# A change to a kernel

A Trainium2 kernel in Tile. Each change is traced through the code before it is run; then its result is given, and at the end why.

## The inputs

From the reference program:

~~~python
D_MODEL = 1024
BATCH = 1
SEQ = 2048
DEPTH = 1
CHUNK = 64
Q_BLOCK = 128
DIFF_HEADS = 4
DIFF_HEAD_DIM = 64
DIFF_V_DIM = 2 * DIFF_HEAD_DIM
DIFF_WIDTH = DIFF_HEADS * DIFF_V_DIM
RET_HEADS = 4
RET_KEY_DIM = 64
RET_V_DIM = 128
RET_WIDTH = RET_HEADS * RET_V_DIM
MIX_WIDTH = DIFF_WIDTH + RET_WIDTH
D_FF = 2816
CONV_WIDTH = 3
EPS = 1e-6
IN_SPLIT = (DIFF_HEADS * 2 * DIFF_HEAD_DIM, DIFF_HEADS * 2 * DIFF_HEAD_DIM, DIFF_WIDTH,
            RET_HEADS * RET_KEY_DIM, RET_HEADS * RET_KEY_DIM, RET_WIDTH, RET_WIDTH)
IN_WIDTH = sum(IN_SPLIT)
kernel_name = "hymba_style_diffattn_retention_convffn"
_first_inputs = setup_inputs
_narrow_inputs = setup_inputs
_drawn_inputs = setup_inputs
def setup_inputs(seed: int = 0) -> dict:
    key = jax.random.key(seed)
    ks = jax.random.split(key, 20)
    nrm = lambda k, shape, s: jax.random.normal(k, shape, jnp.float32) * s
    L = DEPTH
    return {
        "x": nrm(ks[0], (BATCH, SEQ, D_MODEL), 1.0),
        "norm_mix_g": 1.0 + nrm(ks[1], (L, D_MODEL), 0.02),
        "w_in": nrm(ks[2], (L, D_MODEL, IN_WIDTH), D_MODEL ** -0.5),
        "lambda_q1": nrm(ks[3], (L, DIFF_HEAD_DIM), 0.1),
        "lambda_k1": nrm(ks[4], (L, DIFF_HEAD_DIM), 0.1),
        "lambda_q2": nrm(ks[5], (L, DIFF_HEAD_DIM), 0.1),
        "lambda_k2": nrm(ks[6], (L, DIFF_HEAD_DIM), 0.1),
        "diff_subln_g": 1.0 + nrm(ks[7], (L, DIFF_V_DIM), 0.02),
        "ret_gn_g": 1.0 + nrm(ks[8], (L, RET_WIDTH), 0.02),
        "w_out": nrm(ks[9], (L, MIX_WIDTH, D_MODEL), MIX_WIDTH ** -0.5),
        "norm_ffn_g": 1.0 + nrm(ks[10], (L, D_MODEL), 0.02),
        "w_up": nrm(ks[11], (L, D_MODEL, 2 * D_FF), D_MODEL ** -0.5),
        "conv_w": nrm(ks[12], (L, CONV_WIDTH, D_FF), CONV_WIDTH ** -0.5),
        "conv_b": nrm(ks[13], (L, D_FF), 0.02),
        "w_down": nrm(ks[14], (L, D_FF, D_MODEL), D_FF ** -0.5),
        "final_norm_g": 1.0 + nrm(ks[15], (D_MODEL,), 0.02),
    }
def setup_inputs(seed=0):
    import zlib
    import numpy as np
    out = dict(_first_inputs(seed))
    spreads = {}
    factors = {'lambda_q1': 3.863,
     'lambda_k1': 2.802,
     'lambda_q2': 8.0,
     'diff_subln_g': 5.207,
     'ret_gn_g': 7.732,
     'norm_ffn_g': 4.268,
     'conv_b': 6.111,
     'final_norm_g': 2.862}
    for name, (base, spread) in spreads.items():
        noise = np.random.default_rng([zlib.crc32(name.encode()), seed]).standard_normal(out[name].shape)
        drawn = base * np.exp(spread * noise) if base else spread * noise
        out[name] = __import__('jax').numpy.asarray(drawn.astype(out[name].dtype))
    for name, factor in factors.items():
        out[name] = (out[name] * factor).astype(out[name].dtype)
    return out
def setup_inputs(seed=0):
    out = dict(_narrow_inputs(seed))
    wider = {'lambda_q2': 11.7, 'diff_subln_g': 3.31, 'ret_gn_g': 3.36, 'final_norm_g': 3.22}
    for name, times in wider.items():
        mean = out[name].mean()
        out[name] = (mean + times * (out[name] - mean)).astype(out[name].dtype)
    return out
def setup_inputs(seed=0):
    import zlib
    import numpy as np
    out = dict(_drawn_inputs(seed))
    spreads = {}
    factors = {'lambda_q2': 8.0}
    for name, (base, spread) in spreads.items():
        noise = np.random.default_rng([zlib.crc32(name.encode()), seed]).standard_normal(out[name].shape)
        drawn = base * np.exp(spread * noise) if base else spread * noise
        out[name] = __import__('jax').numpy.asarray(drawn.astype(out[name].dtype))
    for name, factor in factors.items():
        out[name] = (out[name] * factor).astype(out[name].dtype)
    return out
~~~

## The kernel

This version passes the check below. Parts that the changes do not touch are left out, as marked.

~~~python
import math
from contextlib import ExitStack
import concourse.bass as bass
import concourse.tile as tile
from concourse import mybir
from concourse.masks import make_identity
from concourse._compat import with_exitstack
F32 = mybir.dt.float32
F32R = mybir.dt.float32r
AF = mybir.ActivationFunctionType
ALU = mybir.AluOpType
PSUM = bass.MemoryType.PSUM
DRAM = bass.MemoryType.DRAM
P = 128
S = 2048
D = 1024
KD = D // P
W = 512
NTG = S // W
DFF = 2816
NC_FF = DFF // P
H = 4
HALF = 1024
EPS = 1e-6
SLOPE = [2.0 ** (-8.0 * (h + 1) / H) for h in range(H)]
LAM_INIT = 0.8 - 0.6 * math.exp(-0.3 * 0)
P0_SHIFT = 11.0 * math.log(2.0)
BIG = 1.0e30
SQ_CLAMP = 2.0 ** 64 - 2.0 ** 40
SQ_SCALE = 2.0 ** -20
SUM_LIMIT = (2.0 ** 128 - 2.0 ** 105) * SQ_SCALE * SQ_SCALE
def f32(ap):
    return ap.bitcast(F32)
@with_exitstack
def block_kernel(ctx: ExitStack, tc: tile.TileContext, x, norm_mix_g, w_in, lq1, lk1, lq2, lk2,
# ... lines 36 to 42 left out
    dram = ctx.enter_context(tc.tile_pool(name="dram", bufs=1, space=DRAM))
    const = ctx.enter_context(tc.tile_pool(name="const", bufs=1))
    small = ctx.enter_context(tc.tile_pool(name="small", bufs=4))
    qk_s = [[dram.tile([2, P, S], F32, name=f"qk_s{t}_{h}") for h in range(H)] for t in range(2)]
    v_s = [dram.tile([2, S, P], F32, name=f"v_s{h}") for h in range(H)]
    rqk_s = [[dram.tile([P, S], F32, name=f"rqk_s{t}_{p}") for p in range(2)] for t in range(2)]
    rv_s = dram.tile([S, W], F32, name="rv_s")
    rg_s = dram.tile([S, W], F32, name="rg_s")
    o_s = [dram.tile([2, P, S], F32, name=f"o_s{h}") for h in range(2 * H)]
    x1_s = [dram.tile([P, D], F32, name=f"x1_s{j}") for j in range(S // P)]
    ident = const.tile([P, P], F32, name="ident")
    make_identity(nc, ident)
    ones = const.tile([P, P], F32, name="ones")
    nc.vector.memset(ones, 1.0)
    sqone = const.tile([P, 1], F32, name="sqone")
    nc.vector.memset(sqone, SQ_SCALE * SQ_SCALE)
    mhalf = const.tile([P, 8], F32, name="mhalf")
    nc.vector.memset(mhalf, -0.5)
    mone = const.tile([P, 1], F32, name="mone")
    nc.vector.memset(mone, -1.0)
    NV = 2 * KD + 4 * NC_FF + 1
    vecs = const.tile([P, NV], F32, name="vecs")
    def turn_vectors(pool, n):
        v_ps = pool.tile([P, W], F32, name="px")
        nc.tensor.transpose(out=v_ps[:, :P], in_=rows, identity=ident)
        nc.vector.tensor_copy(out=vecs[:, n], in_=v_ps[:, n])
    gmix, gffn = vecs[:, 0:KD], vecs[:, KD:2 * KD]
    cb = vecs[:, 2 * KD:2 * KD + NC_FF]
    cw = vecs[:, 2 * KD + NC_FF:2 * KD + 4 * NC_FF].rearrange("p (j c) -> p j c", j=3)
    def rstd_of(ss, n, scale):
        r = small.tile([P, 8], F32, name="rstd", bufs=4)[:, :n]
        nc.gpsimd.tensor_scalar(out=r, in0=ss, scalar1=scale, scalar2=EPS, op0=ALU.mult, op1=ALU.add)
        nc.gpsimd.tensor_tensor(out=r, in0=r, in1=mhalf[:, :n], op=ALU.pow)
        return r
    def norm_tile(xt, pool):
        ss = small.tile([P, 2], F32, name="ss", bufs=8)
        for j in range(2):
            junk = pool.tile([P, W], F32, name="junk", bufs=1)
            nc.scalar.activation(out=junk, in_=xt[:, j * W:(j + 1) * W], func=AF.Square, accum_out=ss[:, j:j + 1])
        nc.gpsimd.tensor_tensor(out=ss[:, 0:1], in0=ss[:, 0:1], in1=ss[:, 1:2], op=ALU.add)
        return rstd_of(ss[:, 0:1], 1, 1.0 / D)
    def transpose_steps(xts, g, hi, lo, psum):
        def step(k):
            ps = psum.tile([P, W], F32, name="px")
            for t in range(4):
                nc.tensor.transpose(out=ps[:, t * P:(t + 1) * P], in_=xts[t][:, k * P:(k + 1) * P], identity=ident)
            nc.scalar.activation(out=hi[:, k, :], in_=ps, func=AF.Identity, scale=g[:, k:k + 1])
            nc.vector.scalar_tensor_tensor(out=lo[:, k, :], in0=ps, scalar=g[:, k:k + 1], in1=f32(hi[:, k, :]),
                                           op0=ALU.mult, op1=ALU.subtract)
        return [(0.44, lambda k=k: step(k)) for k in range(KD)]
    def split(hi, lo, raw, eng=None):
        nc.scalar.copy(out=hi, in_=raw)
        (eng or nc.gpsimd).tensor_tensor(out=lo, in0=raw, in1=f32(hi), op=ALU.subtract)
    def mm3(ps, sh, sl, mh, ml, start, stop):
        nc.tensor.matmul(out=ps, lhsT=sh, rhs=mh, start=start, stop=False)
        nc.tensor.matmul(out=ps, lhsT=sh, rhs=ml, start=False, stop=False)
        nc.tensor.matmul(out=ps, lhsT=sl, rhs=mh, start=False, stop=stop)
    clock = [0.0]
    waiting = []
    class Later:
        def __init__(self, us, fn):
            self.at, self.fn = clock[0] + us, fn
            waiting.append(self)
        def now(self):
            if self.fn is not None:
                fn, self.fn = self.fn, None
                waiting.remove(self)
                fn()
    def issue(step):
        cost, fn = step
        fn()
        clock[0] += cost
        for w in list(waiting):
            if w.at <= clock[0]:
                w.now()
    def settle():
        while waiting:
            waiting[0].now()
    def run(steps):
        for step in steps:
            issue(step)
    def merge(*streams, soon=None, hold=None):
        total = [sum(c for c, _ in st) + 1e-9 for st in streams]
        if soon:
            total = [f * t for f, t in zip(soon, total)]
        done, at_, led = [0.0] * len(streams), [0] * len(streams), []
        while True:
            left_ = [n for n in range(len(streams)) if at_[n] < len(streams[n])]
            if not left_:
                return
            n = min(left_, key=lambda n: (done[n] + 0.5 * streams[n][at_[n]][0]) / total[n])
            traced = nc.cur_bb.bb.instructions
            start = len(traced)
            issue(streams[n][at_[n]])
            if hold is not None:
                pe = [i for i in traced[start:] if i.engine == mybir.EngineType.PE]
                if pe and n == 0:
                    led.append((clock[0], pe[-1]))
                elif pe and n == len(streams) - 1:
                    while len(led) > 1 and led[1][0] <= clock[0] - hold:
                        led.pop(0)
                    if led and led[0][0] <= clock[0] - hold:
                        tc.add_manual_dep(pe[0], led[0][1].name, mybir.DependencyInfo(
                            mybir.DependencyClass.NoSync, mybir.DependencyReason.DATA), reason="issue order")
            done[n] += streams[n][at_[n]][0]
            at_[n] += 1
    def weave(*streams):
        out_ = []
        total = [sum(c for c, _ in st) + 1e-9 for st in streams]
        done, at_ = [0.0] * len(streams), [0] * len(streams)
        while True:
            left_ = [n for n in range(len(streams)) if at_[n] < len(streams[n])]
            if not left_:
                return out_
            n = min(left_, key=lambda n: (done[n] + 0.5 * streams[n][at_[n]][0]) / total[n])
            out_.append(streams[n][at_[n]])
            done[n] += streams[n][at_[n]][0]
            at_[n] += 1
# ... lines 161 to 163 left out
    ps_m = stage_ctx.enter_context(tc.tile_pool(name="ps_m", bufs=2, space=PSUM, side="right"))
    ps_x = left.enter_context(tc.tile_pool(name="ps_x", bufs=2, space=PSUM))
    stage = stage_ctx.enter_context(tc.tile_pool(name="stage", bufs=4, side="right"))
    hA = right.enter_context(tc.tile_pool(name="hA", bufs=1, side="right"))
    wpool = right.enter_context(tc.tile_pool(name="w_in", bufs=9, side="right"))
    CW = 256
    def load_raw(g, q):
        raw = wpool.tile([P, 2, CW], F32, name="raw", bufs=3)
        nc.sync.dma_start(out=raw, in_=w_in[2 * q * P:2 * (q + 1) * P, g * CW:(g + 1) * CW]
                          .rearrange("(k p) c -> p k c", p=P))
        return raw
    def split_w(raws, g, k, eng):
        a = wpool.tile([P, CW], F32R, name="wh")
        b = wpool.tile([P, CW], F32R, name="wl")
        split(a, b, raws[k // 2][:, k % 2, :], eng)
        if k % 2 == 1 and len(raws) < KD // 2:
            raws.append(load_raw(g, len(raws)))
        return a, b
    def norm_load(tg, xp=None):
        xts = []
        for t in range(4):
            xt = (xp or stage).tile([P, D], F32, name="xt" if xp else "st")
            nc.sync.dma_start(out=xt, in_=x[(tg * 4 + t) * P:(tg * 4 + t + 1) * P, :])
            r = norm_tile(xt, stage)
            nc.vector.tensor_scalar(out=xt, in0=xt, scalar1=r, scalar2=None, op0=ALU.mult)
            xts.append(xt)
        return xts
    def norm_steps(tg, pool, hT, psum=None, xp=None):
        steps = []
        def begin():
            xts = norm_load(tg, xp)
            hi = pool.tile([P, KD, W], F32R, name="hh")
            lo = pool.tile([P, KD, W], F32R, name="hl")
            hT[tg] = (hi, lo)
            steps.extend(transpose_steps(xts, gmix, hi, lo, psum or ps_x))
        begin()
        return steps
    def norm_later(tg):
        d = []
        return [(0.01, lambda: d.extend(norm_steps(tg, hA, hT)))] + \
            [(0.44, lambda k=k: d[k][1]()) for k in range(KD)]
    def store_T(g, tg, c, ps):
        ts = slice(tg * W, (tg + 1) * W)
        st = stage.tile([P, D], F32R, name="st")
        if g >= 6:
            nc.scalar.activation(out=f32(st[:, :W]), in_=ps, func=AF.Identity, scale=1.0 if g == 6 else 0.125)
            nc.sync.dma_start(out=rqk_s[g - 6][c][:, ts], in_=f32(st[:, :W]))
        else:
            h = (g % 2) * 2 + c
            sc = -0.125 / SLOPE[h] if g < 2 else 1.0
            nc.scalar.activation(out=st[:, :W], in_=ps, func=AF.Identity, scale=sc)
            def low():
                nc.vector.scalar_tensor_tensor(out=st[:, W:], in0=ps, scalar=sc, in1=f32(st[:, :W]),
                                               op0=ALU.mult, op1=ALU.subtract)
                nc.sync.dma_start(out=qk_s[g // 2][h][:, :, ts].rearrange("l p t -> p l t"),
                                  in_=f32(st).rearrange("p (l t) -> p l t", l=2))
            Later(1.5, low)
    def store_N(g, tt, ps):
        rows = slice(tt * P, (tt + 1) * P)
        st = stage.tile([P, D], F32R, name="st")
        if g < 6:
            nc.scalar.activation(out=st[:, :CW], in_=ps, func=AF.Identity)
            def low():
                nc.vector.tensor_tensor(out=st[:, CW:2 * CW], in0=ps, in1=f32(st[:, :CW]), op=ALU.subtract)
                for j in range(2):
                    nc.sync.dma_start(out=v_s[2 * (g - 4) + j][:, rows, :].rearrange("l t e -> t l e"),
                                      in_=f32(st[:, :2 * CW]).rearrange("p (l h e) -> p l h e", l=2, h=2)[:, :, j, :])
            Later(1.0, low)
        else:
            if g < 10:
                nc.scalar.activation(out=f32(st[:, :CW]), in_=ps, func=AF.Identity)
            else:
                nc.scalar.activation(out=f32(st[:, :CW]), in_=ps, func=AF.Tanh, scale=0.5)
                nc.vector.scalar_tensor_tensor(out=f32(st[:, :CW]), in0=f32(st[:, :CW]), scalar=1.0, in1=ps,
                                               op0=ALU.add, op1=ALU.mult)
            nc.sync.dma_start(out=(rv_s if g < 10 else rg_s)[rows, (g % 2) * CW:(g % 2 + 1) * CW],
                              in_=f32(st[:, :CW]))
    def project_steps(hT, tgs, order, eng, w=None):
        steps = []
        cur = {"w": w, "next": [], "raw": None}
        def unit_steps(n, g, tg, sub, is_first, is_last):
            isT = g in (0, 1, 2, 3, 6, 7)
            def step(k):
                if n == 0 and is_first and k == 0 and cur["w"] is None:
                    raws = [load_raw(g, 0), load_raw(g, 1)]
                    cur["w"] = [split_w(raws, g, kk, eng) for kk in range(KD)]
                if is_first and k == 0 and n + 1 < len(order):
                    cur["raw"] = [load_raw(order[n + 1], 0), load_raw(order[n + 1], 1)]
                hh, hl = hT[tg]
                if k == 0:
                    cur["ps"] = ps_m.tile([P, W], F32, name="pm")
                wh, wl = cur["w"][k]
                if isT:
                    cs = slice(sub * P, (sub + 1) * P)
                    mm3(cur["ps"], wh[:, cs], wl[:, cs], hh[:, k, :], hl[:, k, :], k == 0, k == KD - 1)
                else:
                    hs = slice(sub * P, (sub + 1) * P)
                    mm3(cur["ps"][:, :CW], hh[:, k, hs], hl[:, k, hs], wh, wl, k == 0, k == KD - 1)
                if is_last and n + 1 < len(order):
                    cur["next"].append(split_w(cur["raw"], order[n + 1], k, eng))
                if k == KD - 1:
                    if isT:
                        store_T(g, tg, sub, cur["ps"])
                    else:
                        store_N(g, tg * 4 + sub, cur["ps"][:, :CW])
                    if is_last:
                        cur["w"], cur["next"] = cur["next"], []
            return [(0.65 if isT else 0.33, lambda k=k: step(k)) for k in range(KD)]
        for n, g in enumerate(order):
            units = [(tg, sub) for tg in tgs for sub in range(2 if g in (0, 1, 2, 3, 6, 7) else 4)]
            for u, (tg, sub) in enumerate(units):
                steps += unit_steps(n, g, tg, sub, u == 0, u == len(units) - 1)
        return steps
    tab = left.enter_context(tc.tile_pool(name="tab", bufs=1))
    rt = left.enter_context(tc.tile_pool(name="rt", bufs=1))
    kv = left.enter_context(tc.tile_pool(name="kv", bufs=2))
    hB_ctx = ExitStack()
    hB = hB_ctx.enter_context(tc.tile_pool(name="hB", bufs=1))
    ps_b = hB_ctx.enter_context(tc.tile_pool(name="ps_b", bufs=4, space=PSUM))
    hT = {}
    xn = hB_ctx.enter_context(tc.tile_pool(name="xn", bufs=5))
    scratch = xn.tile([P, D], F32, name="xt")
    rows = scratch[:, :P]
    nc.vector.memset(rows, 0.0)
    nc.scalar.dma_start(out=rows[0:KD, :], in_=norm_mix_g[0].rearrange("(k p) -> k p", p=P))
    steps0 = norm_steps(0, hA, hT, ps_b)
    turn_vectors(ps_b, slice(0, KD))
    raw0 = [load_raw(6, 0), load_raw(6, 1)]
    w0 = [split_w(raw0, 6, k, nc.vector) for k in range(KD)]
    run(steps0)
    B0 = project_steps(hT, [0, 1], [6, 7, 8, 9, 10, 11, 0, 1, 2, 3, 4, 5], nc.vector, w0)
    merge(norm_steps(1, hB, hT, ps_b, xn), B0[:2 * KD])
    B0 = B0[2 * KD:]
    run(B0[:6 * KD])
    B0 = B0[6 * KD:]
    o = KD
    for src, n in ((norm_ffn_g[0], KD), (conv_b[0], NC_FF), (conv_w[0], NC_FF), (conv_w[1], NC_FF),
                   (conv_w[2], NC_FF), (diff_subln_g[0], 1)):
        nc.sync.dma_start(out=rows[o:o + n, :], in_=src.rearrange("(k p) -> k p", p=P))
        o += n
    turn_vectors(ps_b, slice(KD, NV))
    gsub = const.tile([P, 1], F32, name="gsub")
    nc.gpsimd.tensor_scalar(out=gsub, in0=vecs[:, NV - 1:NV], scalar1=1.0 - LAM_INIT, scalar2=0.0,
                            op0=ALU.mult, op1=ALU.add)
    lam4 = scratch[:, P:P + 256].rearrange("p (j c) -> p j c", j=4)
    for j, l in enumerate((lq1, lk1, lq2, lk2)):
        nc.sync.dma_start(out=lam4[:, j, :], in_=l.broadcast_to([P, 64]))
    lprod = scratch[:, 384:512].rearrange("p (j c) -> p j c", j=2)
    lsum = small.tile([P, 2], F32, name="lsum", bufs=1)
    for j in range(2):
        nc.vector.tensor_tensor(out=lprod[:, j, :], in0=lam4[:, 2 * j, :], in1=lam4[:, 2 * j + 1, :], op=ALU.mult)
        nc.vector.tensor_reduce(out=lsum[:, j:j + 1], in_=lprod[:, j, :], axis=mybir.AxisListType.X, op=ALU.add)
    lexp = small.tile([P, 2], F32, name="lexp", bufs=1)
    nc.scalar.activation(out=lexp, in_=lsum, func=AF.Exp)
    neglam = const.tile([P, 1], F32, name="neglam")
    nc.vector.tensor_tensor(out=neglam, in0=lexp[:, 0:1], in1=lexp[:, 1:2], op=ALU.subtract)
    nc.vector.tensor_scalar(out=neglam, in0=neglam, scalar1=LAM_INIT, scalar2=-1.0,
                            op0=ALU.add, op1=ALU.mult)
    OFF = S - P
    dist = tab.tile([P, S], F32, name="dist")
    pin = tc.keep_in_program_order
    nc.gpsimd.iota(dist, pattern=[[1, S]], base=-OFF, channel_multiplier=-1, allow_small_or_imprecise_dtypes=True)
    pin(nc.scalar.activation(out=dist, in_=dist, func=AF.Abs))
    nc.gpsimd.memset(dist[0:64, OFF + 64:OFF + P], BIG)
    lg = [math.log1p(-2.0 ** (-5 - h)) for h in range(4)]
    ikq = xn.tile([P, D], F32, name="xt")[:, :P]
    nc.gpsimd.iota(ikq, pattern=[[1, P]], base=0, channel_multiplier=-1, allow_small_or_imprecise_dtypes=True)
    pin(nc.scalar.activation(out=ikq, in_=ikq, func=AF.Abs))
    irow = xn.tile([P, D], F32, name="xt")[:, :P]
    nc.gpsimd.iota(irow, pattern=[[1, P]], base=1, channel_multiplier=0, allow_small_or_imprecise_dtypes=True)
    icol = tab.tile([P, 1], F32, name="icol")
    nc.gpsimd.iota(icol, pattern=[[0, 1]], base=127, channel_multiplier=-1, allow_small_or_imprecise_dtypes=True)
    dtab = tab.tile([P, 2, 2, P], F32, name="dtab")
    qdec = tab.tile([P, 2, P], F32, name="qdec")
    kdec = tab.tile([P, 2, 2], F32, name="kdec")
# ... lines 339 to 346 left out
    gn = tab.tile([P, 2, 256], F32, name="gn")
    nc.sync.dma_start(out=gn.rearrange("p a b -> p (a b)"), in_=ret_gn_g.broadcast_to([P, W]))
    qbd = [tab.tile([P, 2, 2, P], F32, name=f"qbd{j}") for j in range(2)]
    for j in range(2):
        nc.gpsimd.memset(qbd[j], 0.0)
    gam = tab.tile([P, 2], F32, name="gam")
    state = [tab.tile([P, P], F32, name=f"state{p}") for p in range(2)]
# ... lines 354 to 361 left out
    ps_q = left.enter_context(tc.tile_pool(name="ps_q", bufs=3, space=PSUM))
    ps_o = left.enter_context(tc.tile_pool(name="ps_o", bufs=1, space=PSUM))
    pools = (kv, left.enter_context(tc.tile_pool(name="sp", bufs=5)),
             left.enter_context(tc.tile_pool(name="at", bufs=2)), left.enter_context(tc.tile_pool(name="ob", bufs=1)), 1)
    def retention_steps(units):
        steps = []
        for p, g in units:
            d = {}
            def load(p=p, g=g, d=d):
                rows = slice(g * 256, (g + 1) * 256)
                cs = slice(p * 256, (p + 1) * 256)
                d["qT"] = qT = rt.tile([P, 2, P], F32, name="rqT")
                nc.sync.dma_start(out=qT, in_=rqk_s[0][p][:, rows].rearrange("d (b t) -> d b t", b=2))
                d["kT"] = kT = rt.tile([P, 2, P], F32, name="rkT")
                nc.sync.dma_start(out=kT, in_=rqk_s[1][p][:, rows].rearrange("d (b t) -> d b t", b=2))
                d["v"] = v = rt.tile([P, 2, 256], F32, name="rv")
                nc.sync.dma_start(out=v, in_=rv_s[rows, cs].rearrange("(b t) e -> t b e", b=2))
                d["sg"] = sg = rt.tile([P, 2, 256], F32, name="rg")
                nc.sync.dma_start(out=sg, in_=rg_s[rows, cs].rearrange("(b t) e -> t b e", b=2))
                nc.vector.scalar_tensor_tensor(out=sg, in0=sg, scalar=0.5, in1=gn[:, p:p + 1, :].broadcast_to([P, 2, 256]),
                                               op0=ALU.mult, op1=ALU.mult)
                for j in range(2):
                    js = slice(j * 64, (j + 1) * 64)
                    nc.scalar.copy(out=qbd[0][js, j], in_=qT[js])
                    nc.vector.tensor_tensor(out=qbd[1][js, j], in0=qT[js],
                                            in1=qdec[js, p:p + 1, :].broadcast_to([64, 2, P]), op=ALU.mult)
            def scores(p=p, d=d):
                kT = d["kT"]
                k_ps = ps_x.tile([P, 2, 2, 64], F32, name="px")
                for b in range(2):
                    nc.tensor.transpose(out=k_ps[:, b].rearrange("p j d -> p (j d)"), in_=kT[:, b, :], identity=ident)
                d["kd"] = kd = rt.tile([P, 2, 2, 64], F32, name="rkd")
# ... lines 394 to 396 left out
                d["aT"] = aT = rt.tile([P, 2, 2, P], F32, name="raT")
                s_ps = ps_x.tile([P, 2, 2, P], F32, name="px")
# ... lines 399 to 401 left out
            def block(b, p=p, d=d):
# ... lines 403 to 405 left out
                u_ps = ps_x.tile([P, P], F32, name="px")
# ... lines 407 to 409 left out
                o_ps = ps_x.tile([P, 2, P], F32, name="px")
# ... lines 411 to 416 left out
                if b == 0:
                    d["y"] = rt.tile([P, 2, 2, P], F32, name="ry")
                y = d["y"]
                mv = small.tile([P, 2, 2], F32, name="mv")
                for j in range(2):
                    st6 = small.tile([P, 6], F32, name="st6")
# ... lines 423 to 425 left out
                def norm():
                    for j in range(2):
                        nc.vector.tensor_scalar(out=y[:, b, j, :], in0=o_ps[:, j, :], scalar1=mv[:, j, 0:1],
                                                scalar2=r[:, j:j + 1], op0=ALU.subtract, op1=ALU.mult)
                d["norm"] = Later(3.0, norm)
            def gate(d=d):
                d["norm"].now()
                yf = d["y"].rearrange("p b j e -> p (b j e)")
                nc.vector.tensor_tensor(out=yf, in0=yf, in1=d["sg"].rearrange("p b e -> p (b e)"), op=ALU.mult)
            def store(p=p, g=g, d=d):
                t_ps = ps_x.tile([P, 2, 2, P], F32, name="px")
# ... lines 437 to 439 left out
                stf = stage.tile([P, D], F32R, name="st")
# ... lines 441 to 443 left out
                def low():
                    nc.vector.tensor_tensor(out=st[:, 1], in0=tv, in1=f32(st[:, 0]), op=ALU.subtract)
                    for j in range(2):
                        nc.sync.dma_start(out=o_s[4 + 2 * p + j][:, :, g * 256:(g + 1) * 256].rearrange("l e t -> e l t"),
                                          in_=f32(st[:, :, j, :]))
# ... lines 449 to 453 left out
    def attention_steps(pools, hs, tbs, ahead):
        kv, sp, at, ob, nob = pools
        nk = (tbs[-1] + 1) * W
        heads, pairs = {}, []
        def load_head(h):
            kst = []
            for i in range(2):
                kt = kv.tile([P, S], F32R, name="kst", bufs=3)[:, :nk]
# ... lines 462 to 466 left out
            for c in range(nk // W):
                for l in range(2):
                    t = kv.tile([P, 4, P], F32R, name="v", bufs=8)
# ... lines 470 to 472 left out
        def load_q(d):
            h, b0 = d["h"], d["b0"]
            d["q"] = []
            for i in range(2):
                for l in range(2):
                    qt = kv.tile([P, 256], F32R, name=f"q{i}{l}")
                    for u in range(2):
                        nc.sync.dma_start(out=f32(qt[u * 64:(u + 1) * 64, :]),
                                          in_=qk_s[0][h][l, i * 64:(i + 1) * 64, b0 * P:b0 * P + 256])
                    d["q"].append(qt)
# ... lines 483 to 487 left out
        def score_steps(n, t):
# ... lines 489 to 494 left out
            def step(i, k0):
                grp = d["grp"]
                if i == 0 and k0 == 0:
                    if t == 0 and d["j"] == 0:
                        grp["sum0"] = small.tile([P, 4], F32, name="sum0")
                        grp["ssum"] = small.tile([P, 4], F32, name="ssum")
# ... lines 501 to 504 left out
                if k0 == 0:
                    if nk > HALF:
                        loc[i] = sp.tile([P, S], F32, name="s")
                    elif i == 0:
                        both = sp.tile([P, S], F32, name="s")
# ... lines 510 to 513 left out
                ps = ps_q.tile([P, W], F32, name="pq")
# ... lines 515 to 517 left out
                m2 = small.tile([P, 1], F32, name="m", bufs=8)
# ... lines 519 to 526 left out
                if i == 0:
                    mb = small.tile([P, 1], F32, name="mb")
# ... lines 529 to 532 left out
                sum1 = small.tile([P, 1], F32, name="sum1")
                nc.scalar.activation(out=s[:, :nkt], in_=s[:, :nkt], func=AF.Exp, bias=m2, scale=-1.0, accum_out=sum1)
                rs1 = small.tile([P, 1], F32, name="rs1")
# ... lines 536 to 541 left out
                def differ(c):
                    cs = slice(c * W, min((c + 1) * W, nkt))
                    nc.vector.scalar_tensor_tensor(out=s0[:, cs], in0=s1[:, cs], scalar=rs1, in1=s0[:, cs],
                                                   op0=ALU.mult, op1=ALU.add)
# ... lines 546 to 548 left out
        def value_steps(n):
            d = pairs[n]
            nb = d["b0"] + 2
            loc = {}
            def turn(kp):
                for t in range(2):
                    for later in d["a"][t][1][:kp // 2 + 1]:
                        later.now()
                a_ps = ps_q.tile([P, 2, 2, P], F32, name="pq")
                for u in range(2):
                    for t in range(2):
                        kb = 2 * kp + u
                        nc.tensor.transpose(out=a_ps[:, u, t, :], in_=d["a"][t][0][:, kb * P:(kb + 1) * P], identity=ident)
                ah = at.tile([P, 2, 256], F32R, name="ah")
                al = at.tile([P, 2, 256], F32R, name="al")
                apf = a_ps.rearrange("p u t q -> p u (t q)")
                nc.scalar.copy(out=ah, in_=apf)
                loc[kp] = (ah, al, apf)
            def low(kp):
                ah, al, apf = loc[kp]
                nc.vector.tensor_tensor(out=al, in0=apf, in1=f32(ah), op=ALU.subtract)
            def product(kp):
                if kp == 0:
                    loc["o"] = ps_o.tile([P, 256], F32, name="o_ps")
                vt = heads[d["h"]][1]
                ah, al, _ = loc[kp]
                for u in range(2):
                    kb = 2 * kp + u
                    mm3(loc["o"], vt[0][kb], vt[1][kb], ah[:, u, :], al[:, u, :], kb == 0, kb == nb - 1)
            def close():
                grp = d["grp"]
                if n >= nob and "sums" in pairs[n - nob]:
                    pairs[n - nob]["sums"].now()
                while d["j"] == 0 and len(last_finish) >= nob:
                    last_finish.pop(0).now()
                if d["j"] == 0:
                    grp["oT"] = ob.tile([P, W], F32, name="oT")
                qs = slice(d["j"] * 256, (d["j"] + 1) * 256)
                nc.scalar.copy(out=grp["oT"][:, qs], in_=loc["o"])
                d["sq"] = sq = ob.tile([P, 256], F32, name="sq")
                nc.vector.tensor_scalar(out=sq, in0=loc["o"], scalar1=SQ_CLAMP, scalar2=-SQ_CLAMP,
                                        op0=ALU.min, op1=ALU.max)
                nc.gpsimd.tensor_tensor(out=sq, in0=sq, in1=sq, op=ALU.mult)
                d["sums"] = Later(6.0, lambda: sums(n))
            half_ = nb // 2
            st = []
            lead = LEAD
            for kp in range(min(lead, half_)):
                st += [(0.44, lambda kp=kp: turn(kp)), (0.01, lambda kp=kp: low(kp))]
            for kp in range(half_):
                if kp + lead < half_:
                    st.append((0.44, lambda kp=kp: turn(kp + lead)))
                st.append((0.65, lambda kp=kp: product(kp)))
                if kp + lead < half_:
                    st.append((0.01, lambda kp=kp: low(kp + lead)))
            st.append((0.01, close))
            return st
        def sums(n):
            d = pairs[n]
            ss_ps = ps_x.tile([P, 2], F32, name="px")
            for t in range(2):
                nc.tensor.matmul(out=ss_ps[:, t:t + 1], lhsT=d["sq"][:, t * P:(t + 1) * P], rhs=sqone,
                                 start=True, stop=True)
            nc.vector.tensor_copy(out=d["grp"]["ssum"][:, 2 * d["j"]:2 * d["j"] + 2], in_=ss_ps)
            if d["j"] == 0:
                return
            grp = d["grp"]
            rc = small.tile([P, 4], F32, name="rc")
            nc.vector.reciprocal(out=rc, in_=grp["sum0"])
            tt = small.tile([P, 4], F32, name="tt")
            nc.vector.tensor_tensor(out=tt, in0=grp["ssum"], in1=rc, op=ALU.mult)
            nc.vector.tensor_tensor(out=tt, in0=tt, in1=rc, op=ALU.mult)
            ok = small.tile([P, 4], F32, name="ok")
            nc.gpsimd.tensor_scalar(out=ok, in0=tt, scalar1=SUM_LIMIT, scalar2=None, op0=ALU.is_lt)
            nc.gpsimd.tensor_scalar(out=tt, in0=tt, scalar1=SUM_LIMIT, scalar2=0.0, op0=ALU.min, op1=ALU.max)
            f = rstd_of(tt, 4, 1.0 / (P * SQ_SCALE * SQ_SCALE))
            nc.gpsimd.tensor_tensor(out=rc, in0=rc, in1=ok, op=ALU.mult)
            nc.gpsimd.tensor_tensor(out=f, in0=f, in1=rc, op=ALU.mult)
            grp["dg"] = []
            while last_finish:
                last_finish.pop(0).now()
            for t in range(4):
                dg = ob.tile([P, P], F32, name="dg", bufs=4)
                nc.gpsimd.tensor_scalar(out=dg, in0=ident, scalar1=f[:, t:t + 1], scalar2=0.0,
                                        op0=ALU.mult, op1=ALU.add)
                grp["dg"].append(dg)
            last_finish.append(Later(13.0, lambda: finish(n)))
        def finish(n):
            d = pairs[n]
            grp, h, tb = d["grp"], d["h"], d["tb"]
            b_ps = ps_x.tile([P, W], F32, name="px")
            for t in range(4):
                nc.tensor.matmul(out=b_ps[:, t * P:(t + 1) * P], lhsT=ones, rhs=grp["dg"][t], start=True, stop=True)
            oT = grp["oT"]
            nc.vector.scalar_tensor_tensor(out=oT, in0=b_ps, scalar=gsub, in1=oT, op0=ALU.mult, op1=ALU.mult)
            stf = stage.tile([P, D], F32R, name="st")
            st = stf.rearrange("p (l t) -> p l t", l=2)
            split(st[:, 0, :], st[:, 1, :], oT, nc.vector if tbs[-1] == 3 else None)
            nc.sync.dma_start(out=o_s[h][:, :, tb * W:(tb + 1) * W].rearrange("l e t -> e l t"), in_=f32(st))
        def begin():
            load_head(hs[0])
            load_q(pairs[0])
        N = len(pairs)
        steps = [(0.01, begin)] + score_steps(0, 0) + score_steps(0, 1)
        if N > 1:
            steps += score_steps(1, 0)
        for n in range(N):
            during, after = [], []
            if n + 1 < N:
                during = score_steps(n + 1, 1)
            if n + 2 < N:
                sc = score_steps(n + 2, 0)
                during, after = during + sc[:len(sc) // 2], sc[len(sc) // 2:]
            steps += weave(value_steps(n), during) + after
        return steps
    def out_proj_steps(todo):
        steps = []
        cur = {"w": [], "next": [], "raw": []}
        def load_raw_o(n):
            k = len(cur["raw"])
            raw = wo.tile([P, W], F32, name="wraw", bufs=2)
            nc.sync.dma_start(out=raw, in_=w_out[k * P:(k + 1) * P, n * W:(n + 1) * W])
            cur["raw"].append(raw)
        def split_o(n, k):
            a = wo.tile([P, W], F32R, name="woh", bufs=8)
            b = wo.tile([P, W], F32R, name="wol", bufs=8)
            split(a, b, cur["raw"][k], nc.vector if k % 2 else nc.gpsimd)
            if len(cur["raw"]) < 2 * H:
                load_raw_o(n)
            return a, b
        def load_o(n, tt):
            rows = slice(tt * P, (tt + 1) * P)
            oh = wo.tile([P, 2, 2 * H, P], F32R, name="oh")
            for k in range(2 * H):
                nc.sync.dma_start(out=f32(oh[:, :, k, :]), in_=o_s[k][:, :, rows].rearrange("l e t -> e l t"))
            xt = wo.tile([P, W], F32, name="xt", bufs=XB)
            nc.sync.dma_start(out=xt[:, :W], in_=x[rows, n * W:(n + 1) * W])
            return oh, xt
        def step(u, k):
            n, tt = todo[u]
            change = u + 1 < len(todo) and todo[u + 1][0] != n
            if k == 0:
                if u == 0:
                    for _ in range(2):
                        load_raw_o(n)
                    cur["o"] = load_o(n, tt)
                    cur["w"] = [split_o(n, kk) for kk in range(2 * H)]
                if change:
                    cur["raw"], cur["next"] = [], []
                    for _ in range(2):
                        load_raw_o(todo[u + 1][0])
                cur["ps"] = ps_m.tile([P, W], F32, name="pm")
                if u + 1 < len(todo):
                    cur["on"] = load_o(*todo[u + 1])
            oh, xt = cur["o"]
            wh, wl = cur["w"][k]
            mm3(cur["ps"], oh[:, 0, k, :], oh[:, 1, k, :], wh, wl, k == 0, k == 2 * H - 1)
            if change:
                cur["next"].append(split_o(todo[u + 1][0], k))
            if k == 2 * H - 1:
                nc.vector.tensor_tensor(out=xt[:, :W], in0=cur["ps"], in1=xt[:, :W], op=ALU.add)
                nc.sync.dma_start(out=x1_s[tt][:, n * W:(n + 1) * W], in_=xt[:, :W])
                if u + 1 < len(todo):
                    cur["o"] = cur["on"]
                if change:
                    cur["w"] = cur["next"]
        return [(0.65, lambda u=u, k=k: step(u, k)) for u in range(len(todo)) for k in range(2 * H)]
    DIFF_FIRST = [0, 1, 2, 3, 4, 5, 6, 7, 8, 9, 10, 11]
    SOON, AH1, LEAD = (1.0, 1.0, 1.0), 1, 2
    XB = 2
    H1, H2, H3 = 10.0, None, 5.0
    SOON2, SOON3 = (1.0, 1.0, 1.0), (1.0, 1.0, 1.0)
    merge(attention_steps(pools, range(H), [0, 1], AH1), retention_steps([(p, g) for g in range(4) for p in range(2)]),
          project_steps(hT, [2], DIFF_FIRST, nc.gpsimd) + norm_later(3), soon=SOON, hold=H1)
    merge(attention_steps(pools, range(H), [2], 2), retention_steps([(p, g) for g in range(4, 6) for p in range(2)]),
          project_steps(hT, [3], DIFF_FIRST, nc.gpsimd), soon=SOON2, hold=H2)
    settle()
    right.close()
    wo_ctx = ExitStack()
    wo = wo_ctx.enter_context(tc.tile_pool(name="wo", bufs=2, side="right"))
    outp = out_proj_steps([(0, t) for t in range(12)] + [(1, t) for t in range(16)] + [(0, t) for t in range(12, 16)])
    n_side = 21 * 2 * H
    merge(attention_steps(pools, range(H), [3], 2), retention_steps([(p, g) for g in range(6, 8) for p in range(2)]),
          outp[:n_side], soon=SOON3, hold=H3)
    settle()
    left.close()
    fA = ctx.enter_context(tc.tile_pool(name="fA", bufs=1))
    fw = ctx.enter_context(tc.tile_pool(name="fw", bufs=3))
    ps_t = ctx.enter_context(tc.tile_pool(name="ps_t4", bufs=2, space=PSUM))
    gfin = fA.tile([P, D], F32, name="gfin")
    nc.sync.dma_start(out=gfin, in_=final_norm_g.rearrange("(l d) -> l d", l=1).broadcast_to([P, D]))
    halo = fA.tile([P, NC_FF, 2], F32, name="halo")
    nc.vector.memset(halo, 0.0)
    def h2T_steps(half):
        steps, res = [], []
        for tg in range(2):
            d = {}
            def begin(tg=tg, d=d):
                ys = []
                for t in range(4):
                    y = fA.tile([P, D], F32, name="y", bufs=4)
                    nc.sync.dma_start(out=y, in_=x1_s[half * 8 + 4 * tg + t])
                    r = norm_tile(y, fA)
                    nc.vector.tensor_scalar(out=y, in0=y, scalar1=r, scalar2=None, op0=ALU.mult)
                    ys.append(y)
                hi = fA.tile([P, KD, W], F32R, name="h2h", bufs=2)
                lo = fA.tile([P, KD, W], F32R, name="h2l", bufs=2)
                res.append((hi, lo))
                d["steps"] = transpose_steps(ys, gffn, hi, lo, ps_t)
            steps.append((0.01, begin))
            steps += [(0.44, lambda k=k, d=d: d["steps"][k][1]()) for k in range(KD)]
        return steps, res
    def up_w(half, c, eng=None):
        ws = []
        for part in range(2):
            raw = fw.tile([P, D], F32, name="raw")
            col = part * DFF + c * P
            nc.sync.dma_start(out=raw.rearrange("p (k c) -> p k c", k=KD),
                              in_=w_up[:, col:col + P].rearrange("(k p) c -> p k c", p=P))
            a = fw.tile([P, KD, P], F32R, name="wh")
            b = fw.tile([P, KD, P], F32R, name="wl")
            split(a.rearrange("p k c -> p (k c)"), b.rearrange("p k c -> p (k c)"), raw, eng)
            ws.append((a, b))
        return ws
# ... lines 773 to 778 left out
    fa = ctx.enter_context(tc.tile_pool(name="fa", bufs=2))
    ps_u = ctx.enter_context(tc.tile_pool(name="ps_u", bufs=2, space=PSUM))
    ps_d = ctx.enter_context(tc.tile_pool(name="ps_d", bufs=2, space=PSUM))
    G = 2
    def down_w(c):
        raw = fw.tile([P, D], F32, name="raw")
        nc.sync.dma_start(out=raw, in_=w_down[c * P:(c + 1) * P, :])
        a = fa.tile([P, D], F32R, name="dh")
        b = fa.tile([P, D], F32R, name="dl")
        split(a, b, raw)
        return a, b
    def up_steps(half, c, h2, gs, ds):
        d = {}
        def step(tg, part, k):
            if tg == 0 and part == 0 and k == 0:
                d["ws"] = ahead_w.pop((half, c), None) or up_w(half, c)
                d["g"] = (fa.tile([P, HALF], F32R, name="gh"), fa.tile([P, HALF], F32R, name="gl"))
                gs.append(d["g"])
                d["prev"] = halo[:, c, :]
            if k == 0:
                d[part] = ps_u.tile([P, W], F32, name="pa" if part == 0 else "pb")
# ... lines 800 to 805 left out
            if part == 0:
                pa = d[0]
                asb = fa.tile([P, W + 2], F32, name="asb")
# ... lines 809 to 811 left out
                cv = d["cv"] = fa.tile([P, W], F32, name="cv")
# ... lines 813 to 828 left out
    def down_steps(half, c0, gs, ds, x1):
        last = c0 + G >= NC_FF
        cur = {}
        def step(tt, n, q):
            rows = slice(tt * P, (tt + 1) * P)
            ns = slice(n * W, (n + 1) * W)
            if q == 0:
                cur["ps"] = ps_d.tile([P, W], F32, name="pd")
# ... lines 837 to 840 left out
            nc.vector.tensor_tensor(out=x1[tt][:, ns], in0=cur["ps"], in1=x1[tt][:, ns], op=ALU.add)
# ... lines 842 to 850 left out
    def load_x1(half):
        x1 = []
        for tt in range(8):
            x1.append(fa.tile([P, D], F32, name="x1", bufs=8))
            nc.sync.dma_start(out=x1[tt], in_=x1_s[half * 8 + tt])
        return x1
# ... lines 857 to 880 left out
_INS = ['x', 'norm_mix_g', 'w_in', 'lambda_q1', 'lambda_k1', 'lambda_q2', 'lambda_k2', 'diff_subln_g',
        'ret_gn_g', 'w_out', 'norm_ffn_g', 'w_up', 'conv_w', 'conv_b', 'w_down', 'final_norm_g']
def kernel(**inputs):
# ... lines 884 to 888 left out
    for name in _INS:
        a = _np.ascontiguousarray(inputs[name])
        arrays[f"in_{name}_dram"] = a
        args.append(nc.dram_tensor(f"in_{name}_dram", a.shape, mybir.dt.from_np(a.dtype), kind="ExternalInput").ap())
    args.append(nc.dram_tensor("out_0_dram", (1, S, D), F32, kind="ExternalOutput").ap())
# ... lines 894 to 898 left out
~~~

## The check

Each version is built for the chip and then run in the instruction-level simulator with its race detector on. The run must end, and the outputs must be finite and agree with the reference within bounds. A version can fail by a data race, a semaphore race, a deadlock, NaN or inf, wrong values, a read of memory that it has not written, or a refusal by the build. The simulator fills memory that was never written with NaN and refuses most reads of bytes that still belong to an earlier tile. Tile gives a tile its slot at its first write; tiles of one tag take their slots in the order in which the code first writes them, while other ready work may be reordered; a deadlock over slots is found when the kernel is built.

## Change 1, to the kernel above

~~~diff
--- before.py
+++ after.py
@@ -52,8 +52,6 @@
     x1_s = [dram.tile([P, D], F32, name=f"x1_s{j}") for j in range(S // P)]
     ident = const.tile([P, P], F32, name="ident")
     make_identity(nc, ident)
-    ones = const.tile([P, P], F32, name="ones")
-    nc.vector.memset(ones, 1.0)
     sqone = const.tile([P, 1], F32, name="sqone")
     nc.vector.memset(sqone, SQ_SCALE * SQ_SCALE)
     mhalf = const.tile([P, 8], F32, name="mhalf")
@@ -179,29 +177,31 @@
         if k % 2 == 1 and len(raws) < KD // 2:
             raws.append(load_raw(g, len(raws)))
         return a, b
-    def norm_load(tg, xp=None):
-        xts = []
+    def norm_load(tg, tiles):
         for t in range(4):
-            xt = (xp or stage).tile([P, D], F32, name="xt" if xp else "st")
-            nc.sync.dma_start(out=xt, in_=x[(tg * 4 + t) * P:(tg * 4 + t + 1) * P, :])
-            r = norm_tile(xt, stage)
-            nc.vector.tensor_scalar(out=xt, in0=xt, scalar1=r, scalar2=None, op0=ALU.mult)
-            xts.append(xt)
-        return xts
-    def norm_steps(tg, pool, hT, psum=None, xp=None):
-        steps = []
-        def begin():
-            xts = norm_load(tg, xp)
-            hi = pool.tile([P, KD, W], F32R, name="hh")
-            lo = pool.tile([P, KD, W], F32R, name="hl")
-            hT[tg] = (hi, lo)
-            steps.extend(transpose_steps(xts, gmix, hi, lo, psum or ps_x))
-        begin()
-        return steps
-    def norm_later(tg):
-        d = []
-        return [(0.01, lambda: d.extend(norm_steps(tg, hA, hT)))] + \
-            [(0.44, lambda k=k: d[k][1]()) for k in range(KD)]
+            nc.sync.dma_start(out=tiles[t], in_=x[(tg * 4 + t) * P:(tg * 4 + t + 1) * P, :])
+            r = norm_tile(tiles[t], stage)
+            nc.vector.tensor_scalar(out=tiles[t], in0=tiles[t], scalar1=r, scalar2=None, op0=ALU.mult)
+        return tiles
+    def norm_steps(tg, pool, hT, psum, xp, name="xt"):
+        xts = norm_load(tg, [xp.tile([P, D], F32, name=name) for t in range(4)])
+        hi = pool.tile([P, KD, W], F32R, name="hh")
+        lo = pool.tile([P, KD, W], F32R, name="hl")
+        hT[tg] = (hi, lo)
+        return transpose_steps(xts, gmix, hi, lo, psum)
+    def norm_later(tg, pool, hT, xp):
+        d = {}
+        def load():
+            both = [xp.tile([P, 2 * D], F32, name="s") for t in range(2)]
+            d["x"] = norm_load(tg, [both[t // 2][:, t % 2 * D:(t % 2 + 1) * D] for t in range(4)])
+        def turn(k):
+            if k == 0:
+                hi = pool.tile([P, KD, W], F32R, name="hh")
+                lo = pool.tile([P, KD, W], F32R, name="hl")
+                hT[tg] = (hi, lo)
+                d["steps"] = transpose_steps(d["x"], gmix, hi, lo, ps_x)
+            d["steps"][k][1]()
+        return [(0.01, load)], [(0.44, lambda k=k: turn(k)) for k in range(KD)]
     def store_T(g, tg, c, ps):
         ts = slice(tg * W, (tg + 1) * W)
         st = stage.tile([P, D], F32R, name="st")
@@ -286,7 +286,7 @@
     rows = scratch[:, :P]
     nc.vector.memset(rows, 0.0)
     nc.scalar.dma_start(out=rows[0:KD, :], in_=norm_mix_g[0].rearrange("(k p) -> k p", p=P))
-    steps0 = norm_steps(0, hA, hT, ps_b)
+    steps0 = norm_steps(0, hA, hT, ps_b, stage, "st")
     turn_vectors(ps_b, slice(0, KD))
     raw0 = [load_raw(6, 0), load_raw(6, 1)]
     w0 = [split_w(raw0, 6, k, nc.vector) for k in range(KD)]
@@ -623,22 +623,19 @@
             nc.gpsimd.tensor_scalar(out=tt, in0=tt, scalar1=SUM_LIMIT, scalar2=0.0, op0=ALU.min, op1=ALU.max)
             f = rstd_of(tt, 4, 1.0 / (P * SQ_SCALE * SQ_SCALE))
             nc.gpsimd.tensor_tensor(out=rc, in0=rc, in1=ok, op=ALU.mult)
-            nc.gpsimd.tensor_tensor(out=f, in0=f, in1=rc, op=ALU.mult)
-            grp["dg"] = []
+            ff = small.tile([P, 4], F32, name="ff")
+            nc.gpsimd.tensor_tensor(out=ff, in0=f, in1=rc, op=ALU.mult)
+            grp["f"] = ff
             while last_finish:
                 last_finish.pop(0).now()
-            for t in range(4):
-                dg = ob.tile([P, P], F32, name="dg", bufs=4)
-                nc.gpsimd.tensor_scalar(out=dg, in0=ident, scalar1=f[:, t:t + 1], scalar2=0.0,
-                                        op0=ALU.mult, op1=ALU.add)
-                grp["dg"].append(dg)
             last_finish.append(Later(13.0, lambda: finish(n)))
         def finish(n):
             d = pairs[n]
             grp, h, tb = d["grp"], d["h"], d["tb"]
             b_ps = ps_x.tile([P, W], F32, name="px")
             for t in range(4):
-                nc.tensor.matmul(out=b_ps[:, t * P:(t + 1) * P], lhsT=ones, rhs=grp["dg"][t], start=True, stop=True)
+                nc.tensor.transpose(out=b_ps[:, t * P:(t + 1) * P], in_=grp["f"][:, t:t + 1].broadcast_to([P, P]),
+                                    identity=ident)
             oT = grp["oT"]
             nc.vector.scalar_tensor_tensor(out=oT, in0=b_ps, scalar=gsub, in1=oT, op0=ALU.mult, op1=ALU.mult)
             stf = stage.tile([P, D], F32R, name="st")
@@ -662,10 +659,11 @@
             steps += weave(value_steps(n), during) + after
         return steps
     def out_proj_steps(todo):
+        ks = [0, 1, 2, 4, 5, 6, 7, 3]
         steps = []
         cur = {"w": [], "next": [], "raw": []}
         def load_raw_o(n):
-            k = len(cur["raw"])
+            k = ks[len(cur["raw"])]
             raw = wo.tile([P, W], F32, name="wraw", bufs=2)
             nc.sync.dma_start(out=raw, in_=w_out[k * P:(k + 1) * P, n * W:(n + 1) * W])
             cur["raw"].append(raw)
@@ -679,7 +677,7 @@
         def load_o(n, tt):
             rows = slice(tt * P, (tt + 1) * P)
             oh = wo.tile([P, 2, 2 * H, P], F32R, name="oh")
-            for k in range(2 * H):
+            for k in ks:
                 nc.sync.dma_start(out=f32(oh[:, :, k, :]), in_=o_s[k][:, :, rows].rearrange("l e t -> e l t"))
             xt = wo.tile([P, W], F32, name="xt", bufs=XB)
             nc.sync.dma_start(out=xt[:, :W], in_=x[rows, n * W:(n + 1) * W])
@@ -702,7 +700,7 @@
                     cur["on"] = load_o(*todo[u + 1])
             oh, xt = cur["o"]
             wh, wl = cur["w"][k]
-            mm3(cur["ps"], oh[:, 0, k, :], oh[:, 1, k, :], wh, wl, k == 0, k == 2 * H - 1)
+            mm3(cur["ps"], oh[:, 0, ks[k], :], oh[:, 1, ks[k], :], wh, wl, k == 0, k == 2 * H - 1)
             if change:
                 cur["next"].append(split_o(todo[u + 1][0], k))
             if k == 2 * H - 1:
@@ -716,10 +714,13 @@
     DIFF_FIRST = [0, 1, 2, 3, 4, 5, 6, 7, 8, 9, 10, 11]
     SOON, AH1, LEAD = (1.0, 1.0, 1.0), 1, 2
     XB = 2
+    XL = 24
     H1, H2, H3 = 10.0, None, 5.0
     SOON2, SOON3 = (1.0, 1.0, 1.0), (1.0, 1.0, 1.0)
+    p2 = project_steps(hT, [2], DIFF_FIRST, nc.gpsimd)
+    n3a, n3b = norm_later(3, hA, hT, pools[1])
     merge(attention_steps(pools, range(H), [0, 1], AH1), retention_steps([(p, g) for g in range(4) for p in range(2)]),
-          project_steps(hT, [2], DIFF_FIRST, nc.gpsimd) + norm_later(3), soon=SOON, hold=H1)
+          p2[:-XL] + n3a + p2[-XL:] + n3b, soon=SOON, hold=H1)
     merge(attention_steps(pools, range(H), [2], 2), retention_steps([(p, g) for g in range(4, 6) for p in range(2)]),
           project_steps(hT, [3], DIFF_FIRST, nc.gpsimd), soon=SOON2, hold=H2)
     settle()
@@ -727,7 +728,7 @@
     wo_ctx = ExitStack()
     wo = wo_ctx.enter_context(tc.tile_pool(name="wo", bufs=2, side="right"))
     outp = out_proj_steps([(0, t) for t in range(12)] + [(1, t) for t in range(16)] + [(0, t) for t in range(12, 16)])
-    n_side = 21 * 2 * H
+    n_side = 24 * 2 * H
     merge(attention_steps(pools, range(H), [3], 2), retention_steps([(p, g) for g in range(6, 8) for p in range(2)]),
           outp[:n_side], soon=SOON3, hold=H3)
     settle()
~~~

### Trace

1. Hunks in order.
 - `ones` and its memset are deleted.
 - `norm_load`, `norm_steps` and `norm_later` take their tiles from the caller; `norm_later` now uses two `[P, 2 * D]` tiles of tag "s" in `sp` (bufs=5) and returns a load list and a transpose list.
 - `steps0` passes `stage, "st"`.
 - `sums` writes a new tile `ff`; the four `dg` tiles go.
 - `finish` transposes a broadcast column of `ff` into `b_ps` (tag "px").
 - `out_proj_steps` walks heads in the order `ks`.
 - The first merge places the norm load 24 steps before the end of `p2`.
 - `n_side` goes from 21 to 24 units of 8 steps.

2. Is `ones` still read anywhere? In the printed lines its only reader was the matmul in `finish`, which is replaced. Left-out lines are not judged.

3. `norm_steps(0, hA, hT, ps_b, stage, "st")` makes four tiles of "st", bufs=4, written at t=0..3. These are the same four slots as before. `norm_steps(1, hB, hT, ps_b, xn)` makes four "xt" tiles; with `scratch` that is five, and `xn` has bufs=5. Whether the call for group 2 lies in left-out lines 354 to 361, and with which arguments, is not visible.

4. `norm_later` views: t=0 gives `both[0][:, 0:1024]`, t=1 `both[0][:, 1024:2048]`, t=2 and t=3 the same halves of `both[1]`. `[P, 2048]` F32 equals the shape of the score tiles. Each half is written by its DMA before `norm_tile` reads it. `turn(0)` sets `d["steps"]` before it is indexed, and `hT[3]` is set there, ahead of the second merge, whose steps read `hT[tg]` only when run. `hT[2]` is a separate key, so the last 24 steps of `p2` still find their tiles. The new "hh" waits for the last readers of group 2, all traced earlier.

5. Can the two extra "s" tiles block the score tiles? Scores there keep one tile per (n, t), since nk = 1024 is not above `HALF`. With 16 pairs, the last allocation is score (15, 1), early in the weave with value_steps(14). The third stream costs about 125.8 + 3.5 = 129.3; the load stands 24 * 0.33 + 3.52 = 11.4 before its end, or 91.2% of the way. Value steps of a last pair with nb = 8 cost 4 * 1.09 = 4.4. The score costs are left out; with about 0.44 a step the attention stream is near 86, and 91.2% lies about 7.6 before its end, some 1.8 into the 5.0 of the weave with pair 14. The last score tile is asked for before that. The norm tiles then wait only for transposes of pair 14. That estimate rests on costs that are not printed, so a slot cycle stays possible but unsupported.

6. `ff`: tag "ff", bufs=4, written in `sums` and read in `finish`. `while last_finish` runs the older finish before the new one is queued, so at most two are live. The product goes to a separate tile from `f`, so the "rstd" slot is released early.

7. Is the transpose equal to the old product? Old: sum over k of 1 * diag(f)[k, q] = f[q] on each partition. New: in[k, m] = f[k] for every m, and `out = in.T @ identity` gives out[m, q] = f[q]. Both operands are fp32 in SBUF, the output is fp32 in PSUM, 128 x 128, four blocks filling one 2 KiB bank. The step of 0 lies in the free dimension; dim 0 still steps partitions. Nothing accumulates, and the Trainium skill's PSUM page says that transposes packed into one bank, each with its first flag, are fine. Values agree.

8. `ks = [0, 1, 2, 4, 5, 6, 7, 3]`. Position 0 loads rows of block 0; position 3 loads block 4; position 7 loads block 3. `split_o(n, k)` indexes `cur["raw"][k]` by position, so `cur["w"][3]` is block 4. The matmul pairs it with `oh[:, 0, ks[3], :]`, head 4. `load_o` fills all eight indices. The permutation is consistent, at the change of n as well, where `cur["raw"]` restarts empty and its length selects `ks[0]`, `ks[1]`.

9. `n_side = 24 * 2 * H` = 192 steps, units u = 0..23. `todo` holds (0, 0..11) at indices 0..11, (1, 0..15) at 12..27 and (0, 12..15) at 28..31. Unit 23 is (1, 11), whose rows 1408..1535 belong to tb=2 and were written before the second `settle()`. So do the units' own operands suffice? For the products, yes.

10. There is also the prefetch. At k == 0 the step runs `if u + 1 < len(todo): cur["on"] = load_o(*todo[u + 1])`. First trip u=0 loads (0, 1). Middle u=12 loads (1, 1). Last u=23 loads todo[24] = (1, 12): rows 1536..1663. `load_o` reads `o_s[k][:, :, rows]` for all eight k, and columns 1536 and up are tb=3, the block that this very merge produces. With 21 units the last prefetch was todo[21] = (1, 9), rows 1152..1279, which is tb=2 and complete.

11. Is head 3's tb=3 block written in trace order before that read? Its writer is the `o_s[h][:, :, tb * W:(tb + 1) * W]` DMA in `finish(n)`. `finish` is queued by `sums(n)` as `Later(13.0, ...)`, and `sums` by `close()` as `Later(6.0, ...)`. For the last pair, `close` is the final step of the attention stream. `merge` picks the smallest (done + half cost) / total: `close` scores practically 1.0, while step (23, 0) scores (184 + 0.5) / 192 = 0.961. The factors are all 1.0. So the prefetch is issued before the last `close`, and the last `finish` comes later still, out of `settle()` after the merge.

12. Does putting 3 last in `ks` help? It reorders the eight DMAs inside one `load_o`, all traced at step (23, 0). The dependency tracker takes accesses in trace order: a read traced before the write gives a write-after-read edge, not a wait for the data. Nothing else writes columns 1536..1663 of `o_s[3]`: the earlier merges wrote columns 0..1535. So the DMA reads DRAM bytes that no instruction has written. Whichever head came last in the left-out pair order would be hit the same way.

13. Is the stale tile used? At u=23, k=7, `cur["o"] = cur["on"]`; unit 24 later multiplies `oh[:, 0, 3, :]` into the result for rows 1536..1663, columns 512..1023. The load is not repeated.

14. Weighing: the slot question of step 5 is only possible. The prefetch of step 10 follows from the printed indices and merge keys on every schedule. The forecast is a read of never-written DRAM in `o_s[3]`; the NaN fill reaching the output would be its consequence.

Verdict before the run: it reads memory that it has not written, or goes out of bounds (chance of passing: 4 in 100).

### Result

The version produced NaN or inf.

~~~text
NonfiniteError: o_s3_84 has 32768 nan elements, 100%
~~~

## Trying a fix

Steps 10 to 12 found this: the prefetch at (23, 0) reads head 3's tb=3 columns. One `load_o` DMA covers 128 * 2 * 128 = 32768 elements, the message's 100%. `n_side = 24 * 2 * H` set it off; unit 24 must load after the second `settle()`.

~~~diff
--- before.py
+++ after.py
@@ -697,5 +697,7 @@
                         load_raw_o(todo[u + 1][0])
                 cur["ps"] = ps_m.tile([P, W], F32, name="pm")
-                if u + 1 < len(todo):
+                if u * 2 * H == n_side:
+                    cur["o"] = load_o(n, tt)
+                if u + 1 < len(todo) and (u + 1) * 2 * H != n_side:
                     cur["on"] = load_o(*todo[u + 1])
             oh, xt = cur["o"]
~~~

Unit 23 loads nothing ahead, and unit 24 loads its own tiles at its first step, likely run in a left-out line after the merge and `settle()`, so every `finish` write is traced first. All 24 units stay in the merge. Units 24 and 25 then load together, into the two "oh" slots of units 22 and 23, whose readers are already traced. The numbers of the transpose in `finish` and any left-out use of `n_side` remain small risks. Chance of passing: 90 in 100.

The patched version passed the check.

The NaN read is gone, and all 24 units stay in the third merge; the patched version was not run on a chip. The patch cures the fault. "unit 24 must load after" is too wide: only head 3's slice was reported. Holding back just the `ks[-1]` DMA might keep the rest of unit 24's prefetch, which the patch gives up. Where the remaining `outp` runs was guessed, and the pass supports it.

## Why change 1 failed

The deciding rule is Tile's: a load traced before the write of its bytes gets no wait for that data. Before the change, 21 units in the merge ended with the prefetch of todo[21] = (1, 9), columns 1152 to 1279, already written.

A chip would be harmed too: the load would fetch whatever the DRAM held, and unit 24 would multiply it. Not run there.

The trace in hindsight. Steps 10 and 11 decided it: the prefetch of todo[24], and merge keys 184.5/192 = 0.961 against nearly 1.0 for `close`. The check reported the NaN on the DRAM tensor and not on the output that step 14 mentions. The message settles step 12's guess about which head is last: it names head 3. Step 5 rested on left-out score costs; the patched version keeps those norm tiles and `XL` unchanged, so its slot doubt closes for the build. Its sentence that the norm tiles wait only for transposes of pair 14 is not exact: with five slots and the four score tiles of pairs 14 and 15 asked for, the first norm tile takes the slot of a tile of pair 13, and only the second waits for pair 14. Steps 7 and 8, the transpose and `ks`, are likewise kept and passed the simulator. Steps 2 and 3 left unseen lines unjudged.

To carry over. When more units of a prefetching stream are moved beside their producer, check the last unit's prefetch of the next unit, not only its own operands, against the producer's deferred final write.
